# A change to a kernel

A Trainium2 kernel in raw Bass. Each change is traced through the code before it is run; then its result is given, and at the end why.

## The inputs

From the reference program:

~~~python
D_MODEL = 2048
BATCH = 1
SEQ = 512
DEPTH = 1
CHUNK = 64
Q_BLOCK = 128
HEAD_DIM = 128
N_FOX_HEADS = 8
N_SB_HEADS = 8
D_FOX = N_FOX_HEADS * HEAD_DIM
D_SB = N_SB_HEADS * HEAD_DIM
D_MIX = D_FOX + D_SB
D_IN = 4 * D_FOX + 3 * D_SB + N_FOX_HEADS
N_KEYS = 128
N_EXPERTS = N_KEYS * N_KEYS
PEER_HEADS = 8
PEER_TOPK = 16
PEER_DKEY = 256
PEER_HALF = PEER_DKEY // 2
PEER_TOK_BLOCK = 128
EPS = 1e-6
kernel_name = "fox_stickbreak_peer_hybrid_block"
_drawn_inputs = setup_inputs
def setup_inputs(seed: int = 0) -> dict:
    key = jax.random.key(seed)
    ks = jax.random.split(key, 14)
    f32 = jnp.float32
    nrm = lambda k, shape, scale: jax.random.normal(k, shape, f32) * scale
    return {
        "x": jax.random.normal(ks[0], (BATCH, SEQ, D_MODEL), f32),
        "attn_norm_g": 1.0 + nrm(ks[1], (DEPTH, D_MODEL), 0.02),
        "w_in": nrm(ks[2], (DEPTH, D_MODEL, D_IN), D_MODEL ** -0.5),
        "b_forget": 3.0 + nrm(ks[3], (DEPTH, N_FOX_HEADS), 0.5),
        "q_norm_g": 1.0 + nrm(ks[4], (DEPTH, HEAD_DIM), 0.02),
        "k_norm_g": 1.0 + nrm(ks[5], (DEPTH, HEAD_DIM), 0.02),
        "w_out": nrm(ks[6], (DEPTH, D_MIX, D_MODEL), D_MIX ** -0.5),
        "ffn_norm_g": 1.0 + nrm(ks[7], (DEPTH, D_MODEL), 0.02),
        "w_peer_q": nrm(ks[8], (DEPTH, D_MODEL, PEER_HEADS * PEER_DKEY), D_MODEL ** -0.5),
        "peer_sub_keys": nrm(ks[9], (DEPTH, PEER_HEADS, 2, N_KEYS, PEER_HALF), PEER_HALF ** -0.5),
        "peer_u": nrm(ks[10], (DEPTH, N_EXPERTS, D_MODEL), D_MODEL ** -0.5),
        "peer_v": nrm(ks[11], (DEPTH, N_EXPERTS, D_MODEL), PEER_HEADS ** -0.5),
    }
def setup_inputs(seed=0):
    import zlib
    import numpy as np
    out = dict(_drawn_inputs(seed))
    spreads = {}
    factors = {'q_norm_g': 7.606, 'k_norm_g': 6.608}
    for name, (base, spread) in spreads.items():
        noise = np.random.default_rng([zlib.crc32(name.encode()), seed]).standard_normal(out[name].shape)
        drawn = base * np.exp(spread * noise) if base else spread * noise
        out[name] = __import__('jax').numpy.asarray(drawn.astype(out[name].dtype))
    for name, factor in factors.items():
        out[name] = (out[name] * factor).astype(out[name].dtype)
    return out
~~~

## The kernel

This version passes the check below. Parts that the changes do not touch are left out, as marked.

~~~python
from contextlib import ExitStack
import concourse.bass as bass
from concourse import mybir
F32 = mybir.dt.float32
F32R = mybir.dt.float32r
BF16 = mybir.dt.bfloat16
U32 = mybir.dt.uint32
ALU = mybir.AluOpType
ACT = mybir.ActivationFunctionType
AX = mybir.AxisListType
P = 128
T = 512
# ... lines 13 to 17 left out
NSB = 8
HEADS = NFOX + NSB
PH = 8
TOPK = 16
NKEYS = 128
GRP = 4
NGRP = NKEYS // GRP
CH = D // 512
LAG = 17
DB = TB - 1
TD = DB * P
PT = 32
PB = 16
UT = TD - PT - PB
FULL = UT // 32
PQ = P // PT
# ... lines 34 to 58 stand in the diff
LOWEST = -3.0e38
MASKED = -1.0e30
N_V = 1
N_VEND = N_V + CH * (HEADS // 4)
N_FOX = N_VEND
N_SB = N_FOX + 3 * NFOX
N_OUT = N_SB + 2 * NSB
# ... lines 66 to 68 left out
OUT_LAST = [N_OUT + OUT_ORDER.index((_c, 3)) for _c in range(CH)]
N_PQ = N_OUT + CH * (HEADS // 4)
N_PRO = N_PQ + 2 * PH
N_MAIN = N_PRO + GRP * LAG
N_TAIL = N_MAIN + 2 * GRP * NMAIN
N_END = N_TAIL + GRP * LAG
# ... lines 75 to 81 stand in the diff
ROW_BUFS = 3
TURN_AHEAD = 3
FC = 40
TAIL_SETS = [(0,)] + [(_r, _r + 1) for _r in range(1, LAG, 2)]
SET_START = [sum(CH * len(_q) for _q in TAIL_SETS[:_n]) for _n in range(len(TAIL_SETS))]
TAIL_UNITS = [(_n, _c, _r) for _n, _q in enumerate(TAIL_SETS) for _c in range(CH) for _r in _q]
assert LAG % 2 == 1 and len(TAIL_UNITS) == GRP * LAG
SLOT_COUNTS = [GM - (_r % 5 == 4) for _r in range(NMAIN)]
_rest = SLOTS - sum(SLOT_COUNTS) - 1
# ... lines 91 to 96 left out
assert GROUP_SLOTS[-1].stop == SLOTS and max(SLOT_COUNTS) <= GM
V_ORDER = [0, *range(LAG, NGRP), *range(1, LAG)]
# ... lines 99 to 102 left out
for _j in range(TB):
# ... lines 104 to 107 left out
def build(nc, x, attn_g, w_f, w_in, b_forget, q_g, k_g, w_out, ffn_g, ffn_row, w_pq, sub_keys, u, v, u_rows,
          v_rows, out):
    ctx = ExitStack()
    with ctx:
        def sb(name, shape, dt=F32):
            return ctx.enter_context(nc.sbuf_tensor(name, shape, dt))
        def sem(name):
            return ctx.enter_context(nc.semaphore(name))
        gate_dram = nc.dram_tensor("gate_scratch", [NGRP, P, NGC, GRP * GT], F32, kind="Internal").ap()
        act_dram = nc.dram_tensor("act_scratch", [NKEYS, P, UT], F32, kind="Internal").ap()
        pair_dram = nc.dram_tensor("pair_scratch", [PB, D], F32, kind="Internal").ap()
        acc_dram = nc.dram_tensor("acc_scratch", [P, DB, D], F32, kind="Internal").ap()
        acc = sb("acc", [P, TB, D])
        mixed = acc[:].rearrange("p a b -> p (a b)")
        xh = sb("xh", [P, KC, T], F32R)
        xl = sb("xl", [P, KC, T], F32R)
        raw = [sb(f"raw{s}", [P, D]) for s in range(2)]
        wh = [sb(f"wh{s}", [P, D], F32R) for s in range(2)]
        wl = [sb(f"wl{s}", [P, D], F32R) for s in range(2)]
        gh = sb("gh", [P, GRP * TD], F32R)
        gl = sb("gl", [P, GRP * TD], F32R)
        ident = sb("ident", [P, P])
        ones = sb("ones", [P, P])
        iota128 = sb("iota128", [P, P])
        iota16 = sb("iota16", [P, TOPK])
        gains = sb("gains", [P, 2, KC])
        qk_gain = sb("qk_gain", [P, 3])
        bf = sb("bf", [PH, 1])
        eps = sb("eps", [P, 1])
        stat = sb("stat", [P, 16])
# ... lines 138 to 144 stand in the diff
        pair_x = acc[:, 0, :]
        pair_rows = [acc[:, 1 + b, :] for b in range(2)]
        squares = at(11408, 1024).bitcast(BF16)
        part = at(12000, TB * CH).rearrange("p (t c) -> p t c", t=TB)
# ... lines 149 to 154 left out
        zeros = at(o_, 512)
# ... lines 156 to 180 left out
        top_i = top_flat.bitcast(U32).rearrange("p (b h c k) -> p b h c k", b=TB, h=PH, c=2)
        idx_f = top_flat.rearrange("p (b h c k) -> p b h c k", b=TB, h=PH, c=2)
        best = at(6144, 512).rearrange("p (b h k) -> p b h k", b=TB, h=PH)
        weight = at(6144, 512).rearrange("p (r k) -> p r k", k=TOPK)
        pos_flat = at(6656, 512).bitcast(U32)
        pos = pos_flat.rearrange("p (b h k) -> p b h k", b=TB, h=PH)
        cand = at(7168, 1024).rearrange("p (b n) -> p b n", b=TB)
        pos2 = [at(7168 + 512 * c, 512).bitcast(U32) for c in range(2)]
        pos2f = [at(7168 + 512 * c, 512) for c in range(2)]
        slots = [at(4096 + 256 * q, 256).rearrange("p (a b) -> p a b", a=2) for q in range(3)]
        slots = [slots[0], slots[1], slots[2], slots[0]]
        slotT = [at(o, 384).rearrange("p (a b) -> p a b", a=3) for o in (6656, 8192)]
        gsum = at(4864, 2 * TB * PH)
        p_idx = at(4928, PN).bitcast(U32)
# ... lines 195 to 202 stand in the diff
        h_out = [at(9616 + D, UT), at(9616 + D + UT, UT)]
        hot_gate = [at(8592, 512), at(8592 + 512, 512)]
        rows_g = [at(0, D), at(D, D), at(4096 + 2 * GRP * TD, D)]
        dots = at(9216, 2 * GM)
        h_grp = at(4096, GRP * TD)
        g_grp = at(4096 + GRP * TD, GRP * TD)
        psum = ctx.enter_context(nc.psum_tensor("bank", [P, 8 * 512], F32))
        banks = [psum[:, 512 * b:512 * b + 512] for b in range(8)]
        gemm_bank = [banks[4], banks[5]]
        main_bank = [banks[4], banks[3]]
        TURN_BANKS = [banks[b] for b in (6, 7, 0, 1, 2, 3)]
        CHUNK_BANKS = [[banks[6], banks[7], banks[4], banks[5]], banks[0:4]]
        V_BANKS = [banks[0:4], banks[4:8], banks[0:4], [banks[6], banks[7], banks[0], banks[1]]]
        GATE_BANKS = [banks[6], banks[7], banks[3], banks[1]]
# ... lines 217 to 222 stand in the diff
        act_groups = act_dram.rearrange("(g e) p t -> g p e t", e=GRP)
        x_loaded = [sem(f"x_loaded{tb}") for tb in range(TB)]
        gain_loaded = sem("gain_loaded")
        const_loaded = sem("const_loaded")
        const_base = sem("const_base")
# ... lines 228 to 282 left out
        slots_turned = sem("slots_turned")
        slotT_done = sem("slotT_done")
        hot_done = sem("hot_done")
# ... lines 286 to 291 stand in the diff
        h_done = sem("h_done")
        h_stored = [sem(f"h_stored{s}") for s in range(2)]
        grp_loaded = sem("grp_loaded")
# ... lines 295 to 300 left out
        chosen_done = sem("chosen_done")
# ... lines 302 to 318 left out
        gwt_done = sem("gwt_done")
# ... lines 320 to 326 left out
        def load(sp, k, src, i=0, stride=0):
# ... lines 328 to 381 left out
        def add_chunk(dve, k, done, c, set_, i=0, stride=0, dstride=0):
            for tb, bank in enumerate(set_):
# ... lines 384 to 389 left out
                nc.vector.tensor_tensor(dst, bank[:], dst, ALU.add).then_inc(chunk_out, 1)
        def add_sets(dve, k, c):
            dve.wait_ge(unit_done, k + 1)
            dst = acc[:, 0:DB, c * 512:(c + 1) * 512]
            nc.vector.tensor_tensor(dst, dense_sum[c % 2], dst, ALU.add).then_inc(chunk_out, DB)
# ... lines 395 to 445 left out
        def scale_rows(dve, z, tb, cols=slice(0, D)):
            dve.wait_ge(inv_done, TB * z + tb + 1)
            nc.vector.tensor_scalar(rows[tb][:, cols], acc[:, tb, cols], stat[:, 8 + tb:9 + tb], None,
                                    ALU.mult).then_inc(row_scaled, 1)
# ... lines 450 to 459 left out
        def tail_weights(buf, r, j=None):
            q = (r + 1) // 2
            first = 8 * (q % 2) + 4 * (r - TAIL_SETS[q][0])
            if j is None:
                return buf[:, first:first + GRP, 0:TD].rearrange("p e (c t) -> p e c t", t=GT)
            return buf[:, first + j, 0:TD]
# ... lines 466 to 474 left out
        def mixed_at(h):
            if isinstance(h, int):
                return mixed[:, h * T:(h + 1) * T]
            return mixed[:, bass.ds(h * T, T)]
        @block.sync
        def _(sp):
            for tb in range(TB):
                sp.dma_start(acc[:, tb, :], x[tb * P:(tb + 1) * P, :]).then_inc(x_loaded[tb], 16)
            sp.dma_start(raw[0][:, 0:KC * PH], w_f).then_inc(raw_loaded[0], 16)
            sp.dma_start(gains[:, 0, :], attn_g).then_inc(const_loaded, 16)
            sp.dma_start(gains[:, 1, :], ffn_g).then_inc(const_loaded, 16)
# ... lines 486 to 496 stand in the diff
            for n in range(3):
                load(sp, N_OUT + n, w_out[n])
            for tb in range(DB):
                load_x(tb)
            for n in (3, 4):
                load(sp, N_OUT + n, w_out[n])
            load(sp, N_OUT + 5, w_out[5])
            load_x(DB)
            sp.dma_start(x_tok, ffn_row.partition_broadcast(P)).then_inc(gain_loaded, 16)
# ... lines 506 to 511 stand in the diff
            sp.wait_ge(chunk_out, 8 + 16)
            sp.dma_start(acc_dram, acc[:, 0:DB, :]).then_inc(acc_stored, 16)
            sp.wait_ge(xl_done, 32)
# ... lines 515 to 518 left out
            for q in range(PQ):
                sp.dma_start(pair_x[q * PT:(q + 1) * PT], rows[DB - 1][P - PT:P]).then_inc(pair_ready, 16)
            sp.dma_start(pair_dram, rows[DB - 1][P - PT - PB:P - PT]).then_inc(side_stored, 16)
            with sp.Fori(1, (2 * PH - 2) // 2) as i:
                for k in (2, 3):
                    load(sp, N_PQ + k, w_pq[i * 2 + k], i, 2)
            load(sp, N_PRO, u[0])
            load(sp, N_PRO + 1, u[1])
            def store_h(et, m, slot, i=0, ms=0):
                evacuated(sp, m, i, ms)
                sp.dma_start(act_dram[et], h_out[slot]).then_inc(h_stored[slot], 16)
            sp.sem_inc(gate_stored, 16)
            for s in range(2):
                sp.sem_inc(h_stored[s], 16)
            for k in range(N_PROUNITS - 1):
                load(sp, N_PRO + k + 2, u[k + 2])
                if k:
                    store_h(k - 1, M_PRO + k - 1, (k - 1) % 2)
                if k == 9:
                    sp.wait_ge(all_chosen, 1)
                    for q in range(QB):
                        sp.dma_start(pb_idx[q * PB:(q + 1) * PB],
                                     p_all[P - PT - PB:P - PT, q * NB:(q + 1) * NB]).then_inc(side_chosen, 16)
                if k == DOT_UNITS[PN - 1] + 1:
                    sp.wait_ge(pair_used, PN)
                    sp.wait_ge(side_stored, 16)
                    for q in range(QB):
                        sp.dma_start(pair_x[q * PB:(q + 1) * PB], pair_dram).then_inc(side_ready, 16)
                if k == DOT_UNITS[-1] + 3:
                    sp.wait_ge(pair_act, 2)
                    sp.wait_ge(side_one, 1)
                    for q in range(QB):
                        sp.dma_start(p_h[P - PT - PB:P - PT, q * NB:(q + 1) * NB],
                                     pb_dots[q * PB:(q + 1) * PB]).then_inc(side_back, 16)
# ... lines 553 to 562 stand in the diff
                    sp.wait_ge(h_stored[s], V_ORDER[r] * 32 + 48)
                sp.dma_start(h_grp.rearrange("p (e t) -> p e t", e=GRP)[:, :, 0:UT],
# ... lines 565 to 571 stand in the diff
            load_gates(V_ORDER[0])
            for k in (N_PROUNITS - 2, N_PROUNITS - 1):
                store_h(k, M_PRO + k, k % 2)
            def main_sp(g, v_units, v_next, last):
                for k in range(8):
                    kk = k + 2
                    if kk < 4:
                        src = u[g * 4 + (GRP * LAG + kk)]
                    elif kk < 8:
                        src = v[v_units + (kk - 4)]
                    elif not last:
                        src = u[g * 4 + (GRP * (LAG + 1) + kk - 8)]
# ... lines 584 to 590 left out
            with sp.Fori(1, NMAIN - 1) as g:
# ... lines 592 to 615 left out
            sp.wait_ge(gather_used, 2 * SLOTS)
# ... lines 617 to 623 left out
        def _(pool):
# ... lines 625 to 629 left out
            nc.gpsimd.memset(minus, -1.0)
            nc.gpsimd.memset(zeros, 0.0).then_inc(const_base, 1)
            pool.wait_ge(const_base, 1)
            nc.gpsimd.iota(iota128[:], [[1, P]], base=0, channel_multiplier=0,
# ... lines 634 to 639 stand in the diff
                                    base=0, pattern=[[1, P]], channel_multiplier=-1)
            nc.gpsimd.affine_select(out=sb_mask, in_=fox_mask, compare_op=ALU.is_gt, fill=MASKED,
                                    base=0, pattern=[[1, P]], channel_multiplier=-1)
            nc.gpsimd.affine_select(out=ident[:], in_=ident[:], compare_op=ALU.not_equal, fill=1.0,
                                    base=0, pattern=[[-1, P]], channel_multiplier=1).then_inc(const_base, 1)
            pool.wait_ge(const_base, 2)
            nc.gpsimd.affine_select(out=fox_mask, in_=fox_mask, compare_op=ALU.is_ge, fill=MASKED,
                                    base=0, pattern=[[-1, P]], channel_multiplier=1)
# ... lines 648 to 650 left out
            nc.gpsimd.tensor_copy(cl, zeros[0:96 + PH])
            nc.gpsimd.tensor_copy(cr, zeros[0:96 + PH]).then_inc(const_base, 1)
            pool.wait_ge(const_base, 3)
            for q in (32, 96):
                nc.gpsimd.tensor_copy(cl[q:q + PH], minus[q:q + PH]).then_inc(decay_ready, 1)
            for q in (0, 64):
                nc.gpsimd.tensor_scalar(cr[q:q + PH], minus[q:q + PH], -1.0, None,
                                        ALU.mult).then_inc(decay_ready, 1)
# ... lines 659 to 664 left out
            with pool.Fori(0, (N_PQ - 1) // 2) as i:
# ... lines 666 to 668 left out
            pool.wait_ge(last_scaled, 2)
            split_lo(pool, N_PQ + 1)
            with pool.Fori(0, (LO_DVE - N_PQ - 2) // 2) as i:
                split_lo(pool, N_PQ + 2, i, 2)
# ... lines 673 to 678 stand in the diff
                if j == PN:
                    pool.wait_ge(side_chosen, 16 * QB)
                mine = p_idx[:, j:j + 1] if j < PN else pb_idx[:, j - PN:j - PN + 1]
                nc.gpsimd.indirect_dma_start(
# ... lines 683 to 689 stand in the diff
            def gather(table, slot, n):
                if n >= ROW_BUFS:
                    pool.wait_ge(gather_used, n - ROW_BUFS + 1)
                nc.gpsimd.indirect_dma_start(
                    out=rows_g[n % ROW_BUFS], out_offset=None, in_=table,
                    in_offset=bass.IndirectOffsetOnAxis(ap=g_idx[:, slot:slot + 1], axis=0)
                ).then_inc(gathered[n % ROW_BUFS], 16)
            for r in range(len(GROUP_SLOTS)):
                for j, slot in enumerate(GROUP_SLOTS[r]):
                    gather(u_rows, slot, turn_of(r, j, False))
                for j, slot in enumerate(GROUP_SLOTS[r]):
                    gather(v_rows, slot, turn_of(r, j, True))
        @block.scalar
        def _(act):
            act.wait_ge(const_base, 1)
# ... lines 705 to 709 left out
            for n, tb in enumerate(SQ_ACT):
# ... lines 711 to 812 left out
            act.wait_ge(unit_done, N_OUT)
# ... lines 814 to 864 left out
            def gelu_act(k, m, slot, et, i=0, ks=0, ets=0):
                act.wait_ge(unit_done, k + 1 + ks * i)
                act.wait_ge(h_stored[slot], 16 + 8 * (et - slot) + 8 * ets * i)
                nc.scalar.activation(h_out[slot], gemm_bank[m % 2][:, 0:UT], ACT.Gelu).then_inc(freed[m % 2], 1)
            def rows_act(b):
# ... lines 870 to 876 left out
                for n in range(4 * (b % 32), 4 * (b % 32) + 4):
                    dst = hot_gate[b % 2][:, n % 4 * P:n % 4 * P + P]
                    act.wait_ge(diff_step, 4 * ACT_ROWS.index(b) + n % 4 + 1)
# ... lines 880 to 882 left out
            for k in range(N_PROUNITS):
# ... lines 884 to 889 left out
                if k == DOT_UNITS[-1] + 1:
                    act.wait_ge(pair_used, PN + NB)
                    nc.scalar.activation(p_dots, p_dots, ACT.Gelu).then_inc(pair_act, 1)
                    nc.scalar.activation(pb_dots, pb_dots, ACT.Gelu).then_inc(pair_act, 1)
                if GATE_STEP * (k + 1 - GATE_FROM) in ACT_ROWS:
                    rows_act(GATE_STEP * (k + 1 - GATE_FROM))
                if GATE_FROM < k <= GATE_FROM + GATE_UNITS:
                    for b in range(GATE_STEP * (k - 1 - GATE_FROM), GATE_STEP * (k - GATE_FROM)):
                        if b % 8 == 0:
                            act.wait_ge(gate_stored, 16 * (b // 8 + 1))
                        act.wait_ge(gate_done, b + 3)
                        nc.scalar.activation(
                            gate_piece.rearrange("p (i t) -> p t i", t=GT)[:, 4 * (b % 8):4 * (b % 8) + 4],
                            GATE_BANKS[b % 4][:].rearrange("p (t i) -> p t i", t=4),
                            ACT.Copy).then_inc(gate_out, 1)
# ... lines 905 to 948 left out
        def _(dve):
            dve.wait_ge(const_ready, 1)
            def lo(k):
                dve.wait_ge(hi_done, k + 1)
                nc.vector.tensor_tensor(wl[k % 2][:], raw[k % 2][:], wh[k % 2][:].bitcast(F32),
                                        ALU.subtract).then_inc(lo_done, 1)
            nc.vector.tensor_copy(wh[0][:, 0:512], zeros).then_inc(forget_step, 1)
            nc.vector.tensor_copy(wh[0][:, 512:KC * FC], zeros[:, 0:KC * FC - 512]).then_inc(forget_step, 1)
# ... lines 957 to 981 left out
            def prob_dve(p):
# ... lines 983 to 986 left out
                for i in range(TB):
                    dve.wait_ge(rsum_inv, p * 4 + i + 1)
                    nc.vector.tensor_scalar(fox_at(prob, i), fox_at(prob, i), fox_stat[:, 8 + i:9 + i],
                                            None, ALU.mult).then_inc(prob_done, 1)
            def turned_dve(p):
                for j in range(TB):
                    dve.wait_ge(pt_done, p * 4 + j + 1)
                    nc.vector.tensor_copy(col_at(probT, j), banks[j][:, 0:(TB - j) * P]).then_inc(pt_out, 1)
            def gate_dve(p):
                evacuated(dve, N_FOX + 3 * p + 2 - M_SHIFT)
                nc.vector.tensor_scalar(gT, gT, 1.0, None, ALU.add).then_inc(gate_step, 1)
# ... lines 998 to 1001 left out
                nc.vector.tensor_tensor(mixed_at(p), banks[6][:], gT, ALU.mult).then_inc(mixed_done, 1)
            def decay_dve(h):
# ... lines 1004 to 1008 left out
                nc.vector.tensor_scalar(cr[96:96 + PH], csum, pick, None, ALU.mult).then_inc(c_ready, 1)
            def rms_dve(h):
# ... lines 1011 to 1013 left out
                for c, (buf, src, dst) in enumerate(((q_sq, q_raw, qn), (k_sq, k_raw, kn))):
                    dve.wait_ge(rinv_done, h * 2 + c + 1)
                    nc.vector.scalar_tensor_tensor(out=dst, in0=src, scalar=qk_gain[:, 2 - c:3 - c], in1=buf,
                                                   op0=ALU.mult, op1=ALU.mult).then_inc(qk_normed, 1)
            def forget_dve():
# ... lines 1019 to 1021 left out
                nc.vector.tensor_tensor(ftmp, gemm_bank[0][0:PH, :], ftmp, ALU.add).then_inc(forget_step, 1)
                dve.wait_ge(forget_step, 4)
                nc.vector.tensor_scalar(flog, ftmp, bf[:, 0:1], None, ALU.add).then_inc(freed[0], 1)
# ... lines 1025 to 1029 left out
                nc.vector.tensor_tensor_scan(csum, cr[0:PH].bitcast(F32), flog, 0.0, ALU.mult,
                                             ALU.add).then_inc(csum_done, 1)
# ... lines 1032 to 1061 left out
            def softplus_dve(s):
                dve.wait_ge(ln_step, s * 2 + 2)
                for j in range(TB):
                    nc.vector.scalar_tensor_tensor(out=col_at(sp_, j), in0=banks[j][:, 0:(TB - j) * P],
                                                   scalar=0.0, in1=col_at(prob, j), op0=ALU.max,
                                                   op1=ALU.add).then_inc(sp_done, 1)
                    dve.wait_ge(sp_done, s * 8 + 2 * j + 1)
                    diag = col_at(sp_, j)[:, 0:P]
                    nc.vector.tensor_tensor(diag, diag, strict, ALU.mult).then_inc(sp_done, 1)
# ... lines 1071 to 1111 left out
            def add_last(tb):
# ... lines 1113 to 1117 left out
                nc.vector.tensor_tensor(dst, CHUNK_BANKS[1][tb][:], dst, ALU.add).then_inc(chunk_out, 1)
            def sum_of(tb):
                dve.wait_ge(sumsq_done, len(SQ_ACT) + TB * (CH - 1) + tb + 1)
                nc.vector.tensor_reduce(stat[:, tb:tb + 1], part[:, tb], AX.X, ALU.add).then_inc(sumsq_total, 1)
# ... lines 1122 to 1139 left out
            nc.vector.tensor_tensor(rows[DB - 1][P // 2:P], rows[DB - 1][P // 2:P], x_tok[P // 2:P],
                                    ALU.mult).then_inc(pair_scaled, 1)
            dve.wait_ge(pair_scaled, 1)
            nc.vector.tensor_tensor(x_tok, rows[DB], x_tok, ALU.mult).then_inc(xtok_done, 1)
            dve.wait_ge(xtok_done, 1)
            nc.vector.memset(stat[:, 13:14], 0.0).then_inc(gate_out, len(GATE_BANKS))
# ... lines 1146 to 1172 left out
            def second_pick(h):
# ... lines 1174 to 1179 left out
                for r in range(2):
# ... lines 1181 to 1184 left out
                    for tb in range(TB):
                        last = nc.vector.max_index(pos[:, tb, h, e], best[:, tb, h, e], cand[:, tb])
                    picked(last)
                    if r == 0:
                        for tb in range(TB):
                            last = nc.vector.match_replace(cand[:, tb], best[:, tb, h, e], cand[:, tb], LOWEST)
# ... lines 1191 to 1199 left out
            nc.vector.tensor_tensor(weight, weight, gsum[:, 0:TB * PH].unsqueeze(2).broadcast_to(
                [P, TB * PH, TOPK]), ALU.subtract).then_inc(diff_done, 1)
            nc.vector.tensor_scalar(pos2[0], pos_flat, 4, None, ALU.logical_shift_right)
            nc.vector.tensor_scalar(pos2[1], pos_flat, 15, None, ALU.bitwise_and)
            picked(nc.vector.tensor_copy(top_flat, top_flat.bitcast(U32)))
            nc.vector.tensor_copy(pos2f[0], pos2[0])
            picked(nc.vector.tensor_copy(pos2f[1], pos2[1]))
            def lookup(t, c, half):
# ... lines 1208 to 1215 stand in the diff
                picked(nc.vector.tensor_tensor(
                    look4, look4.bitcast(F32),
                    idx_f[:, t, 4 * half:4 * half + 4, c, :].unsqueeze(2).broadcast_to([P, PH // 2, TOPK, TOPK]),
                    ALU.mult))
# ... lines 1220 to 1225 stand in the diff
                                      ).then_inc(slotT_done, 1)
                dve.wait_ge(slotT_done, t + 1)
            def hot(b):
                turned_slots = slotT[b // 32 % 2]
                n0 = 4 * (b % 32)
                dve.wait_ge(gate_done, b + 1)
                last = nc.vector.tensor_tensor(
                    gh[:, (b % 2) * 512:(b % 2) * 512 + 512].rearrange("p (t n) -> p t n", t=4),
                    iota128[:].unsqueeze(1).broadcast_to([P, 4, NKEYS]),
                    turned_slots[:, 1, n0:n0 + 4].unsqueeze(2).broadcast_to([P, 4, NKEYS]), ALU.is_equal)
                if n0 == 0:
                    t = b // 32
                    if t:
                        dve.wait_ge(row_done, len([a for a in ACT_ROWS if a < b]))
                    nc.vector.tensor_scalar(minus_g, turned_slots[:, 2, :], -1.0, None,
                                            ALU.mult).then_inc(minus_done, 1)
                if b in ACT_ROWS:
                    dve.wait_ge(minus_done, b // 32 + 1)
                for n in range(n0, n0 + 4) if b not in ACT_ROWS else ():
                    last = nc.vector.tensor_scalar(hot_gate[b % 2][:, (n - n0) * P:(n - n0 + 1) * P], iota128[:],
                                                   turned_slots[:, 0, n:n + 1], turned_slots[:, 2, n:n + 1],
                                                   ALU.is_equal, ALU.mult)
                    if b % 4 == 0 and n == n0:
                        last.then_inc(row_done, 1)
                last.then_inc(hot_done, 1)
            dve.wait_ge(lo_done, LO_DVE)
            def pair_index():
                chosen = slots[DB - 1][P - PT:P]
                for q in range(PQ):
                    nc.vector.scalar_tensor_tensor(
                        out=p_idx[q * PT:(q + 1) * PT], in0=chosen[:, 0, q * PN:(q + 1) * PN], scalar=float(NKEYS),
                        in1=chosen[:, 1, q * PN:(q + 1) * PN], op0=ALU.mult, op1=ALU.add).then_inc(pair_chosen, 1)
                chosen = slots[DB - 1][P // 2:P]
                nc.vector.scalar_tensor_tensor(
                    out=p_all[P // 2:P], in0=chosen[:, 0, :], scalar=float(NKEYS), in1=chosen[:, 1, :],
                    op0=ALU.mult, op1=ALU.add).then_inc(all_chosen, 1)
            def pair_dot(j):
                dve.wait_ge(pair_gathered[j % 2], 16 * (j // 2 + 1))
                if j == PN:
                    dve.wait_ge(side_ready, 16 * QB)
                nc.vector.tensor_tensor_reduce(out=pair_rows[j % 2], in0=pair_rows[j % 2], in1=pair_x, scale=1.0,
                                               scalar=0.0, op0=ALU.mult, op1=ALU.add,
                                               accum_out=p_dots[:, j:j + 1] if j < PN else pb_dots[:, j - PN:j - PN + 1]
                                               ).then_inc(pair_used, 1)
            def pair_weights():
                dve.wait_ge(side_one, 1)
                dve.wait_ge(pair_act, 2)
                for q in range(PQ):
                    nc.vector.tensor_copy(p_h[P - PT:P, q * PN:(q + 1) * PN],
                                          p_dots[q * PT:(q + 1) * PT]).then_inc(pair_step, 1)
                dve.wait_ge(pair_step, PQ)
                dve.wait_ge(side_back, 16 * QB)
# ... lines 1278 to 1295 stand in the diff
            picked(nc.vector.tensor_reduce(gsum[:, 0:TB * PH], weight, AX.X, ALU.add))
            picked(nc.vector.reciprocal(gsum[:, TB * PH:2 * TB * PH], gsum[:, 0:TB * PH]))
            picked(nc.vector.tensor_tensor(weight, weight, gsum[:, TB * PH:2 * TB * PH].unsqueeze(2).broadcast_to(
# ... lines 1299 to 1323 stand in the diff
                if k == 20:
                    dve.wait_ge(side_chosen, 16 * QB)
# ... lines 1326 to 1338 stand in the diff
                                                   op1=ALU.add).then_inc(chosen_done, 1)
                if k == GATE_FROM + GATE_UNITS:
                    nc.vector.memset(stat[:, 15:16], 0.0).then_inc(choice_done, 1)
            def gate_mult(g):
# ... lines 1343 to 1345 left out
                for j in range(GRP) if 1 <= g <= NMAIN else ():
                    evacuated(dve, M_MAIN + GRP * (g - 1) + j)
                nc.vector.tensor_tensor(gated, acts_by_chunk, gated, ALU.mult).then_inc(w_gated, 1)
            def gate_rest(g, hi, lo):
                dve.wait_ge(w_hi, g + 1)
                nc.vector.tensor_tensor(lo, gated, hi.bitcast(F32), ALU.subtract).then_inc(w_lo, 1)
            def dot(r, j):
# ... lines 1353 to 1355 left out
                nc.vector.tensor_tensor_reduce(out=rows_g[b], in0=rows_g[b], in1=x_tok, scale=1.0,
                                               scalar=0.0, op0=ALU.mult, op1=ALU.add,
                                               accum_out=dots[:, j:j + 1]).then_inc(gather_used, 1)
            def coefs(r):
# ... lines 1360 to 1362 left out
                nc.vector.tensor_tensor(dots[:, GM:GM + ns], dots[:, 0:ns], g_wt[:, slots_r.start:slots_r.stop],
                                        ALU.mult).then_inc(coef_done, 1)
            def add_row(r, j):
# ... lines 1366 to 1372 left out
                nc.vector.scalar_tensor_tensor(out=acc[:, DB, :], in0=rows_g[b],
                                               scalar=dots[:, GM + j:GM + j + 1], in1=acc[:, DB, :],
                                               op0=ALU.mult, op1=ALU.add).then_inc(gather_used, 1)
            dve.wait_ge(chosen_done, 1)
            dve.wait_ge(gwt_done, 1)
# ... lines 1378 to 1514 left out
        def _(pe):
            pe.wait_ge(const_ready, 1)
            norm_gemm(pe, 0, 0, 0)
            def sumsq_pe(h):
                if h == 0:
                    pe.wait_ge(v_out, CH * TB)
                for c, buf in enumerate((q_sq, k_sq)):
# ... lines 1522 to 1524 left out
                    nc.tensor.matmul(banks[c][:], ones[:], buf, start=True, stop=True).then_inc(ss_done, 1)
# ... lines 1526 to 1628 left out
            def first_rows(e):
                if e == 2 and e not in waited:
                    waited.add(e)
                    pe.wait_ge(mix_lo, 2)
                return xh[:, e, :]
            for n, (c, q) in enumerate(OUT_ORDER):
# ... lines 1635 to 1639 left out
                chunk_unit(pe, N_OUT + n, CHUNK_BANKS[c % 2], q == 0, q == 3,
                           first_rows if n == 0 else lambda e: xh[:, 4 * q + e, :],
                           lambda e: xl[:, 4 * q + e, :], lambda tb: chunk_free(c, tb), each=True, by_block=q == 3)
            def score_pe(j, i=0):
# ... lines 1644 to 1646 left out
                for tb in range(TB):
                    n = i * 2 + j
                    mm = nc.tensor.matmul(banks[b][:, tb * P:(tb + 1) * P], qp[b][:, tb * P:(tb + 1) * P],
# ... lines 1650 to 1656 left out
                gemm(pe, N_PQ + 2 + j, M_PQ + 2 + j)
            with pe.Fori(1, PH - 1) as i:
                for j in range(2):
                    score_pe(j, i)
# ... lines 1661 to 1670 stand in the diff
                                         best[:, t].rearrange("p h k -> p (h k)"))):
                    mm = nc.tensor.transpose(banks[0][:, a * P:(a + 1) * P], src, ident[:])
# ... lines 1673 to 1679 stand in the diff
                pe.wait_ge(hot_done, i * (4 * GATE_STEP) + b + 1)
                if b % 4 == 0:
                    pe.wait_ge(row_done, i * GATE_STEP + b // 4 + 1)
                pe.wait_ge(gate_out, i * (4 * GATE_STEP) + b + 1)
                for n in range(4):
                    mm = nc.tensor.matmul(GATE_BANKS[b % 4][:, n * P:(n + 1) * P],
                                          gh[:, (b % 2) * 512 + n * P:(b % 2) * 512 + (n + 1) * P].bitcast(F32),
# ... lines 1687 to 1694 stand in the diff
                    def between(part):
# ... lines 1696 to 1716 stand in the diff
            with pe.Fori(0, NMAIN) as g:
                for k in range(GRP):
                    gemm(pe, N_MAIN + k, M_MAIN + k, g, 8, 4, UT, pair=main_bank)
                pe.wait_ge(w_lo, g + 1)
                for c in range(CH):
                    v_chunk(N_MAIN + GRP + c, c, c, lambda e: gh[:, e * TD:(e + 1) * TD],
                            lambda e: gl[:, e * TD:(e + 1) * TD], g, 8, 4)
            for n, (q, c, r) in enumerate(TAIL_UNITS):
# ... lines 1725 to 1728 left out
                chunk_unit(pe, N_TAIL + n, DENSE_BANKS[c % 2], r == members[0], r == members[-1],
                           lambda e: tail_weights(xh, r, e), lambda e: tail_weights(xl, r, e),
                           lambda tb: pe.wait_ge(chunk_out, 19 + 3 * d + tb),
                           each=n == GRP * LAG - 1, by_block=n == GRP * LAG - 1)
# ... lines 1733 to 1785 left out
~~~

## The check

Each version is built for the chip and then run in the instruction-level simulator with its race detector on. The run must end, and the outputs must be finite and agree with the reference within bounds. A version can fail by a data race, a semaphore race, a deadlock, NaN or inf, wrong values, a read of memory that it has not written, or a refusal by the build. The simulator fills memory that was never written with NaN and refuses most reads of bytes that still belong to an earlier tile.

## Change 1, to the kernel above

~~~diff
--- before.py
+++ after.py
@@ -34,25 +34,28 @@
 NMAIN = NGRP - LAG
 GT = 32
 NGC = TD // GT
-GATE_FROM = 16
+GATE_BLOCKS = (1, 2)
+BATCHES = 32 * len(GATE_BLOCKS)
+GATE_FROM = 32
 GATE_STEP = 2
-GATE_UNITS = DB * 32 // GATE_STEP
+GATE_UNITS = BATCHES // GATE_STEP
 GATE_PARTS = (2, 5)
 LOOK_ORDER = (2, 0, 1, 3)
-LOOK_AT = {1: GATE_FROM, 3: GATE_FROM + 38}
-TURN_AT = (13, GATE_FROM + 12, GATE_FROM + 28)
-PAIR_TURN = GATE_FROM + 40
+LOOK_AT = {0: 8, 1: 24, 3: 62}
+TURN_AT = (29, 31)
+PAIR_TURN = GATE_FROM + 24
 GM = 6
 SLOTS = PH * TOPK
 PN = SLOTS // PQ
-ACT_ROWS = [_b for _b in range(0, (TD - PT - PB) // 4, 2 * GATE_STEP)]
+ACT_ROWS = [_b for _b in range(0, BATCHES - (PT + PB) // 4, 2 * GATE_STEP)]
 assert GATE_STEP == 2
 QB = P // PB
 NB = SLOTS // QB
-DOT_UNITS = sorted([8, 9, 11, 12, 13, 14, 15] + list(range(20, 39)) + list(range(21, 38, 3)) +
-                   list(range(40, 52)) + list(range(42, 52, 3)))
-assert len(DOT_UNITS) == PN + NB and DOT_UNITS[PN - 1] == 38 and DOT_UNITS[PN] == 40
-assert GATE_FROM == 16 and UT % 16 == 0 and FULL == UT // GT and PAIR_TURN < GATE_FROM + (SLOTS - PB - PT) // 4 + 32
+DOT_UNITS = sorted([9, 11] + list(range(12, 24)) + [12, 14, 15, 17, 18, 20, 21, 23] + [24, 26] +
+                   2 * list(range(28, 32)) + [_k for _k in range(33, 52) if _k not in (36, 41, 46)])
+assert len(DOT_UNITS) == PN + NB and DOT_UNITS[PN - 1] == 31 and DOT_UNITS[PN] == 33
+assert UT % 16 == 0 and PAIR_TURN + 3 <= GATE_FROM + (BATCHES - (PB + PT) // 4) // GATE_STEP + 1
+FILL = P // GT * GRP * GT
 EPS = 1e-6
 SQ_ACT = (0, 2, 3)
 SCALE = float(HD) ** -0.5
@@ -75,7 +78,7 @@
 N_PROUNITS = GRP * LAG
 LO_DVE = N_PRO + 4
 assert N_PQ % 2 == 1 and (LO_DVE - N_PQ) % 2 == 0
-assert GATE_STEP * GATE_UNITS == DB * 32 and GATE_FROM + GATE_UNITS < N_PROUNITS - 2
+assert GATE_STEP * GATE_UNITS == BATCHES and GATE_FROM + GATE_UNITS < N_PROUNITS - 2
 M_PQ = N_OUT - M_SHIFT
 M_PRO = M_PQ + 2 * PH
 M_MAIN = M_PRO + GRP * LAG
@@ -138,7 +141,10 @@
         warm = sb("warm", [P, 1])
         g_idx = sb("g_idx", [P, SLOTS], U32)
         g_wt = sb("g_wt", [P, SLOTS])
-        arena = sb("arena", [P, 12432])
+        token_of = sb("token_of", [P, 1])
+        place_of = sb("place_of", [P, 1])
+        quarter = sb("quarter", [P, 2], U32)
+        arena = sb("arena", [P, 12512])
         def at(o, n, parts=P):
             return arena[0:parts, o:o + n]
         rows = [at(D * o, D) for o in (0, 1, 3, 2)]
@@ -195,8 +201,12 @@
         p_dots = at(4960, PN)
         p_h = at(4992, SLOTS)
         p_all = at(4992, SLOTS).bitcast(U32)
-        pb_idx = at(12432 - 2 * NB, NB).bitcast(U32)
-        pb_dots = at(12432 - NB, NB)
+        where = at(12336, P).bitcast(U32)
+        pb_idx = at(12464, NB).bitcast(U32)
+        pb_dots = at(12464 + NB, NB)
+        expert_u = at(0, P).bitcast(U32)
+        expert_m = at(P, P).bitcast(U32)
+        partial = at(2 * P, P)
         look = gl[:, 0:1024]
         minus_g = at(7040, P)
         gate_piece = at(0, NKEYS * GT)
@@ -217,6 +227,7 @@
         DENSE_BANKS = [banks[5:8], banks[0:3]]
         dense_sum = [psum[:, 512 * b:512 * (b + DB)].rearrange("p (t n) -> p t n", t=DB) for b in (5, 0)]
         gate_groups = gate_dram.rearrange("g p c n -> g p (c n)")
+        gate_cells = gate_dram.rearrange("g p c (n o) -> (g p c n) o", o=1)
         gate_chunks = gate_dram.rearrange("g p c n -> c p g n")
         acts_by_chunk = h_grp.rearrange("p (e c t) -> p e c t", e=GRP, t=GT)
         gated = g_grp.rearrange("p (c e t) -> p e c t", e=GRP, t=GT)
@@ -286,6 +297,10 @@
         minus_done = sem("minus_done")
         diff_step = sem("diff_step")
         row_done = sem("row_done")
+        gates_zeroed = sem("gates_zeroed")
+        place_step = sem("place_step")
+        placed = sem("placed")
+        scattered = sem("scattered")
         gate_done = sem("gate_done")
         gate_out = sem("gate_out")
         gate_stored = sem("gate_stored")
@@ -486,11 +501,15 @@
             sp.dma_start(qk_gain[:, 0:1], q_g).then_inc(const_loaded, 16)
             sp.dma_start(qk_gain[:, 1:2], k_g).then_inc(const_loaded, 16)
             sp.dma_start(bf[:], b_forget).then_inc(const_loaded, 16)
+            def zero_gates(g):
+                sp.dma_start(gate_groups[g][:, 0:FILL], zeros).then_inc(gates_zeroed, 16)
+            sp.wait_ge(const_base, 1)
             for n in (1, 2):
                 load(sp, n, w_in[n - 1])
             with sp.Fori(0, (N_OUT - 3) // 2) as i:
                 for k in (3, 4):
                     load(sp, k, w_in[i * 2 + k - 1], i, 2)
+                zero_gates(i)
             def load_x(tb):
                 sp.wait_ge(mix_lo, tb + 2)
                 sp.dma_start(acc[:, tb, :], x[tb * P:(tb + 1) * P, :]).then_inc(x_loaded[tb], 16)
@@ -506,6 +525,7 @@
             with sp.Fori(0, 5) as i:
                 for k in (6, 7):
                     load(sp, N_OUT + k, w_out[i * 2 + k], i, 2)
+                zero_gates(i + (N_OUT - 3) // 2)
             load(sp, N_PQ, w_pq[0])
             load(sp, N_PQ + 1, w_pq[1])
             load(sp, N_PQ + 2, w_pq[2])
@@ -553,10 +573,10 @@
                 if k == DOT_UNITS[-1] + 5:
                     sp.wait_ge(pair_used, PN + NB)
                     sp.dma_start(acc[:, 0:DB, :], acc_dram).then_inc(acc_back, 16)
-                for q in range(NGC):
+                for q in range(BATCHES // 8):
                     if k == GATE_FROM + 1 + (8 * q + 7) // GATE_STEP:
                         sp.wait_ge(gate_out, 8 * q + 8 + len(GATE_BANKS))
-                        sp.dma_start(gate_chunks[q], gate_piece.rearrange("p (g n) -> p g n", g=NGRP)
+                        sp.dma_start(gate_chunks[GATE_BLOCKS[0] * P // GT + q], gate_piece.rearrange("p (g n) -> p g n", g=NGRP)
                                      ).then_inc(gate_stored, 16)
             def load_acts(r):
                 for s in range(2):
@@ -565,7 +585,8 @@
                              act_groups[V_ORDER[r]]).then_inc(grp_loaded, 16)
             def load_gates(group):
                 sp.dma_start(g_grp, gate_groups[group]).then_inc(grp_loaded, 16)
-            sp.wait_ge(gate_stored, 16 * NGC + 16)
+            sp.wait_ge(gate_stored, 16 * (BATCHES // 8) + 16)
+            sp.wait_ge(scattered, 16 * SLOTS)
             sp.wait_ge(choice_done, 1)
             load(sp, N_MAIN + 1, u[N_PROUNITS + 1])
             load_acts(0)
@@ -634,6 +655,9 @@
                            allow_small_or_imprecise_dtypes=True)
             nc.gpsimd.iota(iota16[:], [[1, TOPK]], base=0, channel_multiplier=0,
                            allow_small_or_imprecise_dtypes=True)
+            nc.gpsimd.iota(token_of[:], [[0, 1]], base=0, channel_multiplier=1,
+                           allow_small_or_imprecise_dtypes=True)
+            nc.gpsimd.iota(quarter[:, 0:1], [[0, 1]], base=0, channel_multiplier=1)
             nc.gpsimd.affine_select(out=neg_tri, in_=neg_ones, compare_op=ALU.is_ge, fill=0.0,
                                     base=0, pattern=[[-1, P]], channel_multiplier=1)
             nc.gpsimd.affine_select(out=strict, in_=ones[:], compare_op=ALU.is_gt, fill=0.0,
@@ -673,6 +697,20 @@
                 split_lo(pool, N_PQ + 3, i, 2)
             pool.wait_ge(acc_stored, 16)
             pool.wait_ge(pair_chosen, PQ)
+            def scatter_gate(j):
+                if j == 0:
+                    pool.wait_ge(gates_zeroed, 16 * NGRP)
+                    pool.wait_ge(placed, 1)
+                    pool.wait_ge(gwt_done, 1)
+                elif j % TOPK == 0:
+                    pool.wait_ge(scattered, 16 * j)
+                nc.gpsimd.indirect_dma_start(
+                    out=gate_cells, out_offset=bass.IndirectOffsetOnAxis(ap=where[:, j:j + 1], axis=0),
+                    in_=best[:, 0].rearrange("p h k -> p (h k)")[:, j:j + 1], in_offset=None,
+                    compute_op=ALU.add).then_inc(scattered, 16)
+            behind = [0] * 3 + [1 + _j % 2 for _j in range(3, PN)]
+            behind += [(SLOTS - sum(behind)) // NB + (_j < (SLOTS - sum(behind)) % NB) for _j in range(NB)]
+            assert sum(behind) == SLOTS
             for j in range(PN + NB):
                 if j >= 2:
                     pool.wait_ge(pair_used, j - 1)
@@ -683,7 +721,10 @@
                     out=pair_rows[j % 2], out_offset=None, in_=u_rows,
                     in_offset=bass.IndirectOffsetOnAxis(ap=mine, axis=0)
                 ).then_inc(pair_gathered[j % 2], 16)
-            pool.wait_ge(gate_stored, 16 * NGC + 16)
+                for slot in range(sum(behind[:j]), sum(behind[:j + 1])):
+                    scatter_gate(slot)
+            pool.wait_ge(scattered, 16 * SLOTS)
+            pool.wait_ge(gate_stored, 16 * (BATCHES // 8) + 16)
             pool.wait_ge(choice_done, 1)
             nc.gpsimd.memset(h_grp.rearrange("p (e t) -> p e t", e=GRP)[:, :, UT:TD], 1.0).then_inc(ones_set, 1)
             pool.wait_ge(chosen_done, 1)
@@ -1208,8 +1249,6 @@
                 s0 = t * P + 64 * half
                 look3 = look.rearrange("p (s j) -> p s j", j=TOPK)
                 look4 = look.rearrange("p (h k j) -> p h k j", h=PH // 2, k=TOPK)
-                if t == DB:
-                    dve.wait_ge(slots_turned, 1)
                 picked(nc.vector.tensor_tensor(
                     look3, pos2f[c][:, s0:s0 + 64].unsqueeze(2).broadcast_to([P, 64, TOPK]),
                     iota16[:].unsqueeze(1).broadcast_to([P, 64, TOPK]), ALU.is_equal))
@@ -1220,6 +1259,17 @@
                 nc.vector.tensor_reduce(slots[t][:, c, 64 * half:64 * half + 64], look3.bitcast(F32), AX.X,
                                         ALU.add).then_inc(slots_done, 1)
                 dve.wait_ge(slots_done, 4 * LOOK_ORDER.index(t) + 2 * c + half + 1)
+            def place():
+                nc.vector.tensor_copy(expert_u, slots[0][:, 0, :]).then_inc(place_step, 1)
+                nc.vector.tensor_scalar(partial, slots[0][:, 1, :], float(NGC * GRP * GT), place_of[:],
+                                        ALU.mult, ALU.add).then_inc(place_step, 1)
+                dve.wait_ge(place_step, 4)
+                nc.vector.tensor_scalar(expert_m, expert_u, GRP - 1, None, ALU.bitwise_and).then_inc(place_step, 1)
+                nc.vector.scalar_tensor_tensor(out=partial, in0=slots[0][:, 0, :], scalar=float(P * NGC * GT),
+                                               in1=partial, op0=ALU.mult, op1=ALU.add).then_inc(place_step, 1)
+                dve.wait_ge(place_step, 6)
+                nc.vector.scalar_tensor_tensor(out=where, in0=expert_m, scalar=float(GT - P * NGC * GT),
+                                               in1=partial, op0=ALU.mult, op1=ALU.add).then_inc(placed, 1)
             def take_slots(t):
                 dve.wait_ge(slots_turned, t + 1)
                 nc.vector.tensor_copy(slotT[t % 2].rearrange("p a b -> p (a b)"), banks[0][:, 0:3 * P]
@@ -1278,18 +1328,18 @@
                 mine = best[P // 2:P, DB - 1].rearrange("p h k -> p (h k)")
                 nc.vector.tensor_tensor(mine, mine, p_h[P // 2:P], ALU.mult).then_inc(pair_done, 1)
             def take_pair():
-                dve.wait_ge(slots_turned, DB + 1)
-                nc.vector.tensor_copy(slotT[(DB - 1) % 2][:, 2, P - PT - PB:P], banks[0][:, 3 * P - PT - PB:3 * P]
+                dve.wait_ge(slots_turned, len(GATE_BLOCKS) + 1)
+                nc.vector.tensor_copy(slotT[1][:, 2, P - PT - PB:P], banks[0][:, 3 * P - PT - PB:3 * P]
                                       ).then_inc(slotT_done, 1)
-                dve.wait_ge(slotT_done, DB + 1)
-            lo(N_PRO + 4)
-            lookup(2, 0, 0)
-            lo(N_PRO + 5)
-            lookup(2, 0, 1)
-            lo(N_PRO + 6)
-            lookup(2, 1, 0)
-            lo(N_PRO + 7)
-            lookup(2, 1, 1)
+                dve.wait_ge(slotT_done, len(GATE_BLOCKS) + 1)
+            nc.vector.tensor_scalar(quarter[:, 1:2], quarter[:, 0:1], 5, None,
+                                    ALU.logical_shift_right).then_inc(place_step, 1)
+            dve.wait_ge(place_step, 1)
+            nc.vector.scalar_tensor_tensor(out=place_of[:], in0=quarter[:, 1:2], scalar=float(GRP * GT - GT),
+                                           in1=token_of[:], op0=ALU.mult, op1=ALU.add).then_inc(place_step, 1)
+            for n in range(4):
+                lo(N_PRO + 4 + n)
+                lookup(2, n // 2, n % 2)
             pair_index()
             lo(N_PRO + 8)
             dve.wait_ge(gexp_done, 1)
@@ -1299,25 +1349,16 @@
                 [P, TB * PH, TOPK]), ALU.mult))
             nc.vector.tensor_copy(g_wt[:].rearrange("p (h k) -> p h k", h=PH), best[:, DB]).then_inc(gwt_done, 1)
             dve.wait_ge(pair_ready, 16 * PQ)
-            for k in range(8, GATE_FROM):
-                lo(N_PRO + k + 1)
-                if k < 12:
-                    lookup(0, (k - 8) // 2, (k - 8) % 2)
-                if k == TURN_AT[0]:
-                    take_slots(0)
-                for j, at_unit in enumerate(DOT_UNITS):
-                    if at_unit == k:
-                        pair_dot(j)
-            hot(0)
-            hot(1)
-            for k in range(GATE_FROM, N_PROUNITS):
+            for k in range(8, N_PROUNITS):
                 ahead = GATE_STEP * (k - GATE_FROM) + 2
                 lo(N_PRO + k + 1)
-                if ahead < DB * 32:
+                if 0 <= ahead < BATCHES:
                     hot(ahead)
-                for t in (1, DB):
+                for t in LOOK_AT:
                     if LOOK_AT[t] <= k < LOOK_AT[t] + 4:
                         lookup(t, (k - LOOK_AT[t]) // 2, (k - LOOK_AT[t]) % 2)
+                if k == LOOK_AT[0] + 3:
+                    place()
                 for j, at_unit in enumerate(DOT_UNITS):
                     if at_unit == k:
                         pair_dot(j)
@@ -1326,13 +1367,13 @@
                     nc.vector.memset(p_h[P // 2:P - PT], 1.0).then_inc(side_one, 1)
                 if k == DOT_UNITS[-1] + 3:
                     pair_weights()
-                if ahead + 1 < DB * 32:
-                    hot(ahead + 1)
-                for t in range(1, DB):
-                    if k == TURN_AT[t]:
-                        take_slots(t)
+                for n, at_unit in enumerate(TURN_AT):
+                    if at_unit == k:
+                        take_slots(n)
                 if k == PAIR_TURN:
                     take_pair()
+                if 0 <= ahead + 1 < BATCHES:
+                    hot(ahead + 1)
                 if k == LOOK_AT[DB] + 4:
                     nc.vector.scalar_tensor_tensor(out=g_idx[:], in0=slots[DB][:, 0, :], scalar=float(NKEYS),
                                                    in1=slots[DB][:, 1, :], op0=ALU.mult,
@@ -1661,10 +1702,11 @@
                     gemm(pe, N_PQ + 2 + j, M_PQ + 2 + j, i, 2, 2)
             score_pe(0, PH - 1)
             score_pe(1, PH - 1)
-            def turn_slots(t):
+            def turn_slots(n):
+                t = GATE_BLOCKS[n]
                 pe.wait_ge(slots_done, 4 * LOOK_ORDER.index(t) + 4)
-                if t:
-                    pe.wait_ge(slotT_done, t)
+                if n:
+                    pe.wait_ge(slotT_done, n)
                 else:
                     pe.wait_ge(gwt_done, 1)
                 for a, src in enumerate((slots[t][:, 0, :], slots[t][:, 1, :],
@@ -1673,7 +1715,7 @@
                 mm.then_inc(slots_turned, 1)
             def turn_pair():
                 pe.wait_ge(pair_done, 1)
-                pe.wait_ge(slotT_done, DB)
+                pe.wait_ge(slotT_done, len(GATE_BLOCKS))
                 nc.tensor.transpose(banks[0][:, 2 * P:3 * P], best[:, DB - 1].rearrange("p h k -> p (h k)"),
                                     ident[:]).then_inc(slots_turned, 1)
             def gate_batch(b, i):
@@ -1687,8 +1729,9 @@
                                           hot_gate[b % 2][:, n * P:(n + 1) * P], start=True, stop=True)
                 mm.then_inc(gate_done, 1)
             for k in range(GATE_FROM):
-                if k == TURN_AT[0]:
-                    turn_slots(0)
+                for n, at_unit in enumerate(TURN_AT):
+                    if k == at_unit:
+                        turn_slots(n)
                 gemm(pe, N_PRO + k, M_PRO + k, width=UT)
             def gate_units(i):
                 for r in range(4):
@@ -1696,21 +1739,14 @@
                         if part in GATE_PARTS:
                             gate_batch(GATE_STEP * r + GATE_PARTS.index(part), i)
                     gemm(pe, N_PRO + GATE_FROM + r, M_PRO + GATE_FROM + r, i, 4, 4, UT, between)
-            turn_iters = [(TURN_AT[t] - GATE_FROM) // 4 for t in (1, 2)]
-            with pe.Fori(0, turn_iters[0]) as i:
-                gate_units(i)
-            turn_slots(1)
-            with pe.Fori(turn_iters[0], turn_iters[1]) as i:
-                gate_units(i)
-            turn_slots(2)
-            with pe.Fori(turn_iters[1], (PAIR_TURN - GATE_FROM) // 4) as i:
+            with pe.Fori(0, (PAIR_TURN - GATE_FROM) // 4) as i:
                 gate_units(i)
             turn_pair()
             with pe.Fori((PAIR_TURN - GATE_FROM) // 4, GATE_UNITS // 4) as i:
                 gate_units(i)
             for k in range(GATE_FROM + GATE_UNITS, N_PROUNITS):
                 gemm(pe, N_PRO + k, M_PRO + k, width=UT)
-            pe.wait_ge(gate_out, DB * 32 + len(GATE_BANKS))
+            pe.wait_ge(gate_out, BATCHES + len(GATE_BANKS))
             def v_chunk(k, d, c, a_hi, a_lo, i, stride, dstride):
                 chunk_unit(pe, k, DENSE_BANKS[c % 2], True, True, a_hi, a_lo,
                            lambda tb: pe.wait_ge(chunk_out, 19 + 3 * d + tb + 3 * dstride * i), i, stride)
~~~

### Trace

**Step 1. Hunks in order.**
- Constants: only blocks 1 and 2 go through gate batches (BATCHES = 64, GATE_UNITS = 32, GATE_FROM = 32). LOOK_AT, TURN_AT, PAIR_TURN and DOT_UNITS move; FILL is new.
- SBUF: `token_of`, `place_of`, `quarter` are added; the arena grows from 12432 to 12512 words. `where`, `expert_u`, `expert_m`, `partial` are arena views; `pb_idx`, `pb_dots` move.
- DRAM view `gate_cells`; semaphores `gates_zeroed`, `place_step`, `placed`, `scattered`.
- SP: `zero_gates` in two loops, gate stores at chunks 4..11, a wait on `scattered`.
- Pool: two iotas; `scatter_gate` between the pair gathers.
- DVE: `place()`, removal of the `slots_turned` wait in `lookup`, a merged unit loop.
- PE: `turn_slots` by GATE_BLOCKS, fewer loops.

**Step 2. Space.** Bytes per partition: acc 32768, xh and xl 65536, raw/wh/wl 49152, gh and gl 12288, three [P,P] tensors 1536, the two index and weight tensors 1024, arena 50048, small ones about 300. The sum is about 212650, against about 208 KiB. Rounding each tiny tensor up to 32 bytes gives about 212830. It fits, with little left; whether the builder reserves more is not visible.

**Step 3. Zeroing count.** N_OUT = 57, so the first loop makes 27 trips and the second 5: groups 0..31. `16 * NGRP` = 512 matches. FILL = 512 columns = chunks 0..3 = block 0; the batch stores cover 4 + q, q = 0..7. The chunks are disjoint.

**Step 4. Source of the zeroing.** `zeros = at(o_, 512)` lies in the shared arena and is now read by DMA as late as the output projection. Which later buffer covers `o_` depends on lines left out. Among printed waits only the pool's scatter waits on `gates_zeroed`. This remains open as a possible second hazard.

**Step 5. Address arithmetic.** `place_of` = p + 96·(p>>5) = 128·(p//32) + p%32. With expert row a = 4g+e and key b, the sum a·49152 + b·1536 + place + e·(32 − 49152) equals g·196608 + b·1536 + 32e + place, the layout of `gate_dram`. The largest value is about 6.3 million, below 2^24, so fp32 is exact.

**Step 6. place() ordering.** Counts: 1 for quarter, 2 for place_of, 3 and 4 before `wait_ge(place_step, 4)`, 5 and 6 before the next wait. `place_of` is read with no direct wait on 2, but the waits of `lookup` on later DVE work, such as `slots_done`, stand between. The scratch at words 0..384 is `gate_piece` later; ACT writes that after `gate_done`, which needs a later `hot`. That closes it.

**Step 7. Scatter.** Can two adds hit one cell while both are in flight? Within a head a token has 16 distinct experts; across heads, `elif j % TOPK == 0: pool.wait_ge(scattered, 16 * j)` drains everything issued, a full count. The Trainium skill's DMA page warns that an accumulate does not hold its bytes between its read and write; here the wait separates repeats. Weights are final by `gwt_done`, and `load_gates` waits for `16 * SLOTS`. The counts of `behind` sum to 128 by the assertion.

**Step 8. Turns.** Lookup 1 runs at k = 24..27, turn 0 at 29, turn 1 at 31, and `hot(0)` at k = 31, after `take_slots(0)`. `turn_slots(1)` waits `slotT_done` 1, given by the take at 29. The pair turn at 56 follows `pair_weights` at 51 + 3 = 54, and `hot(52)`, the first batch needing token 80, comes at k = 57. ACT_ROWS ends at 48, so no ACT row reads the replaced columns. DOT_UNITS has 32 + 16 entries; gather, dot and scatter waits point backwards. No cycle shows.

**Step 9. The removed wait on `slots_turned`.** `slots[3]` is `slots[0]` at words 4096..4352. Block 0 is no longer turned by PE; its readers are in `place()` on DVE at k = 11, and `lookup(3, ...)` starts at k = 62 behind `placed`'s producer on the same engine, with waits between. This reuse is safe.

**Step 10. The end of the choice.** LOOK_AT[3] went from 54 to 62, so the lookups for block 3 run at k = 62, 63, 64, 65. `g_idx` is formed at `k == LOOK_AT[DB] + 4` = 66, reading `slots[DB]`, words 4096..4352. The signal `if k == GATE_FROM + GATE_UNITS: ... then_inc(choice_done, 1)` fires at 32 + 32 = 64, as in the old version (16 + 48). Formerly `g_idx` came at 58, before the signal; now it comes two units after it.

Who waits on `choice_done`? SP: `sp.wait_ge(choice_done, 1)`, then `load(sp, N_MAIN + 1, ...)`, then `load_acts(0)`, whose DMA writes `h_grp[:, :, 0:UT]`. `h_grp = at(4096, GRP * TD)`, and its first piece is words 4096..4432. That covers all of `slots[3]`.

**Step 11. Does another wait close it?** The other SP waits:
- `gate_stored` 144: last gate store at SP unit 64.
- `scattered` 2048: raised by scatters, which do not depend on `g_idx`.
- `h_stored` at 0·32 + 48: met early.
- `load(N_MAIN + 1)`: its waits are left out. Reuse of the two raw buffers needs lo(N_PRO + 67) to have finished. DVE issues that first in k = 66, since `lo(N_PRO + k + 1)` opens the unit; `g_idx` follows it.

So at best SP knows that DVE passed the last lookup and the `lo` of unit 66. The read of `slots[3]` for `g_idx` is still to come. `chosen_done`, the signal that would prove it, is awaited by the pool only after its own `h_grp` memset, and by DVE; no printed SP line before `load_acts(0)` waits on it.

**Step 12. Neighbours.** The pool memset after `choice_done` writes columns UT:TD, starting at word 4432, outside `slots[3]`; it raises no second overlap there. `load_gates` writes 5632..7168, behind the same incomplete signal.

**Step 13. Weighing.** The sums, scatter addresses and turns hold. The DMA write of `load_acts(0)` over words 4096..4352 and the DVE read forming `g_idx` have nothing ordering them, on any schedule; a second candidate is the arena-resident `zeros` source of step 4, likewise a race. If the DMA happened to land late, values would be right, but an ordering check should still report it. The forecast is a data race.

Verdict before the run: it fails with a data race (chance of passing: 17 in 100).

### Result

The version failed with a data race.

~~~text
RaceCondition: Single-core race (core 0)
WRITE(arena) without proper synchronization with prior op READ(arena) which is DVE instruction #1468, but this WRITE is only synchronized with DVE instructions through #1467. The current op is SDMA packets on HWDGE queue of SP (qSPDynamicHW) engines 0,1,2,3,4,5,6,7,8,9,10,11,12,13,14,15 (#311 on engine 0).
Prior Instruction I-7205 : DVE TensorScalarPtr out=[dt.uint32@g_idx_set:[[128, 128], [1, 128]]] in=[dt.float32@arena_set+4096:[[12512, 128], [1, 128]], 128, dt.float32@arena_set+4224:[[12512, 128], [1, 128]]] op0=AluOpType.mult reverse0=False op1=AluOpType.add reverse1=False apply_transpose=False is_tensor_scalar_addr=False is_scalar_tensor_tensor=True is_tensor_tensor_scan=False negate_second_output=False  update:S[chosen_done]++1
Current Instruction I-528 :  SP DMACopy wait:S[h_stored1]>=48 out=[dt.float32@arena_set+4096:[[12512, 128], [384, 4], [1, 336]]] in=[dt.float32@act_scratch_set:[[336, 128], [43008, 4], [1, 336]]] queue=qSPDynamicHW mode=Copy oob_is_err=True cce_op=AluOpType.bypass single_packet=False ant_dge_precooked=True  update:S[grp_loaded]+=16
~~~

## Trying a fix

Steps 10 and 11 found it: I-528 is `load_acts(0)` writing from word 4096, and I-7205 is DVE #1468, the unit-66 `g_idx` read of `slots[DB]`. SP's knowledge ends at #1467. The repair tried here signals `choice_done` after that read.

~~~diff
--- before.py
+++ after.py
@@ -1379,5 +1379,5 @@
                                                    in1=slots[DB][:, 1, :], op0=ALU.mult,
                                                    op1=ALU.add).then_inc(chosen_done, 1)
-                if k == GATE_FROM + GATE_UNITS:
+                if k == max(GATE_FROM + GATE_UNITS, LOOK_AT[DB] + 4):
                     nc.vector.memset(stat[:, 15:16], 0.0).then_inc(choice_done, 1)
             def gate_mult(g):
~~~

The signal moves from unit 64 to 66, behind `g_idx` on the same queue, so SP and Pool both wait past every lookup. Unit 66 exists, since `N_PROUNITS` is 68, and the raw loads it needs are issued before SP waits, so no cycle appears. The message comes late in the run, which suggests the earlier `zeros` reads passed. Left-out waits and a later hidden fault in the main loop or the values are the remaining risk. Chance of passing: 86 in 100.

The patched version passed the check.

The run confirms that the ordering error is gone, within the check; the patched version was not run on a chip. The patch cures the fault: `choice_done` now follows the read. Pool's `h_grp` memset can no longer start after unit 64. By the message, SP's load was already held behind #1467, the DVE instruction directly before the read. All of the change's own work is kept. `sp.wait_ge(chosen_done, 1)` before `load_acts(0)` is another place to mend; it was not run.

## Why change 1 failed

The deciding rule, from the code and the message: a completion signal orders only the work issued up to it. In the passing kernel `g_idx` was formed at 54 + 4 = 58, ahead of the signal at 16 + 48 = 64, and that order protected `slots[3]` from the load.

On a chip nothing orders the pair, but the read directly follows the instruction SP is ordered behind, while the Trainium skill's DMA page gives about 0.6 µs to an HWDGE first byte; harm is possible, unsettled and not run.

The trace in hindsight. The forecast was right, and by the reported cause. Steps 10 and 11 decided it and hold; step 11 rested on the left-out body of `load` and said so.

Recounting the space sum, the 32 zeroing trips, the cell addresses, the `behind` total, the turns and word 4432 gives the trace's values.

The doubt of step 4, `zeros` read late by DMA and named again in step 13 as a race, is not borne out by the check: the patched version keeps `zero_gates` and its loops unchanged and passed, so step 13 was wrong to call it a race. The build also shows that the space of step 2 sufficed.

To carry over. When a change moves the last read of a buffer, compare its new place with the place that raises the "buffer free" signal, and look for any other wait that covers the read: here the signal stayed at 64 while the read moved from 58 to 66.
